# A change to a kernel

A Trainium2 kernel in raw Bass. Each change is traced through the code before it is run; then its result is given, and at the end why.

## The inputs

From the reference program:

~~~python
D_MODEL = 1024
BATCH = 1
SEQ = 256
DEPTH = 2
GRID_W = 64
CTX_LEN = 256
HEAD_DIM = 64
ATTN_WIDTH = D_MODEL // 2
N_Q_HEADS = ATTN_WIDTH // HEAD_DIM
N_KV_HEADS = N_Q_HEADS // 4
GQA_GROUP = N_Q_HEADS // N_KV_HEADS
KV_WIDTH = N_KV_HEADS * HEAD_DIM
POOL_WINDOWS = (2, 4, 8, 16)
N_POOL_GROUPS = len(POOL_WINDOWS)
POOL_WIDTH = D_MODEL // 4
POOL_GROUP = POOL_WIDTH // N_POOL_GROUPS
N_FOURIER_GROUPS = 4
FOURIER_WIDTH = D_MODEL // 4
FOURIER_GROUP = FOURIER_WIDTH // N_FOURIER_GROUPS
MIX_WIDTH = ATTN_WIDTH + POOL_WIDTH + FOURIER_WIDTH
Q_END = ATTN_WIDTH
K_END = Q_END + KV_WIDTH
KV_END = K_END + KV_WIDTH
POOL_END = KV_END + POOL_WIDTH
IN_WIDTH = POOL_END + FOURIER_WIDTH
D_FF = -(-8 * D_MODEL // (3 * 256)) * 256
Q_BLOCK = 128
ROPE_THETA = 10000.0
EPS = 1e-6
DEPTH_2 = 1
D_MIX = D_MODEL
D_ATT = D_MIX // 2
ATT_HEAD_DIM = 64
ATT_HEADS = D_ATT // ATT_HEAD_DIM
D_MLSTM = D_MIX - D_ATT
MLSTM_HEADS = 4
MLSTM_HEAD_DIM = D_MLSTM // MLSTM_HEADS
def setup_inputs(seed=0):
    out = dict(first_inputs(seed))
    for name, value in second_inputs(seed + 1).items():
        if name != "x":
            out[name + "_2"] = value
    return out
def setup_inputs(seed=0):
    import zlib
    import numpy as np
    out = dict(_drawn_inputs(seed))
    spreads = {}
    factors = {'b_ada': 2.732,
     'g_mix': 4.772,
     'g_ffn': 2.847,
     'q_gain': 8.0,
     'k_gain': 8.0,
     'pool_scale': 6.508,
     'b_ada_2': 3.596,
     'norm1_g_2': 8.0,
     'conv_b_2': 64.0,
     'attn_out_g_2': 8.0,
     'mlstm_out_g_2': 8.0,
     'norm2_g_2': 8.0,
     'b_rg_2': 8.0,
     'b_re_2': 34.337,
     'norm_f_g_2': 8.755}
    for name, (base, spread) in spreads.items():
        noise = np.random.default_rng([zlib.crc32(name.encode()), seed]).standard_normal(out[name].shape)
        drawn = base * np.exp(spread * noise) if base else spread * noise
        out[name] = jnp.asarray(drawn.astype(out[name].dtype))
    for name, factor in factors.items():
        out[name] = (out[name] * factor).astype(out[name].dtype)
    return out
~~~

## The kernel

This version passes the check below. Parts that the changes do not touch are left out, as marked.

~~~python
import numpy as np
import concourse.bass as bass
from concourse import mybir
F32 = mybir.dt.float32
F32R = mybir.dt.float32r
BF16 = mybir.dt.bfloat16
I32 = mybir.dt.int32
U32 = mybir.dt.uint32
ALU = mybir.AluOpType
ACT = mybir.ActivationFunctionType
AX = mybir.AxisListType
D = 1024
# ... lines 13 to 16 left out
N_EXP = 32
CAP = 32
N_EXTRA = 15
BATCH = 8
N_BLOCKS = N_EXP + N_EXTRA
# ... lines 22 to 101 left out
        self.slot, self.landed, self.fill, self.used, self.after = slot, landed, fill, None, None
# ... lines 103 to 114 left out
        load.after, self.inside[k] = self.inside[k], load
# ... lines 116 to 119 left out
        self.parts, self.n, self.N, self.out, self.pair, self.bank, self.after = parts, n, N, None, pair, None, None
def fm(ap, k):
    return ap.rearrange("p (k n) -> p k n", k=k)
def block_program(nc, A):
# ... lines 124 to 148 left out
    ONES = at("ONES", [128, 128], F32, oS + 3072)
# ... lines 150 to 154 left out
    EB = at("EB", [128, 8], F32, oS + 6784)
# ... lines 156 to 215 left out
    WS4 = at("WS4", [128, N_BLOCKS], F32, oZ + 7168)
    PW = at("PW", [128, 4, 128], F32, oG + 14 * KB)
    QW2 = at("QW2", [128, 4, N_BLOCKS], F32, oH + 31 * KB + 256)
# ... lines 219 to 226 left out
    SLOT = [at(f"SLOT{i}", [128, 2, 256], F32, oH + 16 * KB + 2 * KB * i) for i in range(2)]
# ... lines 228 to 237 left out
    PS = [nc.alloc_psum_tensor(f"ps{i}", [128, 512], F32) for i in range(8)]
# ... lines 239 to 261 left out
    s_rtp, s_rta, s_rtd, s_zero, s_close, s_g2, s_rs, d_nf = (
        sem(n) for n in ("s_rtp", "s_rta", "s_rtd", "s_zero", "s_close", "s_g2", "s_rs", "d_nf"))
# ... lines 264 to 266 left out
    s_cvt, s_warm, s_wd, s_gn = sem("s_cvt"), sem("s_warm"), sem("s_wd"), sem("s_gn")
# ... lines 268 to 459 left out
        tile.bank = out % 4 if out is not None else t % 4 if j < 0 else j if j < 4 else (j - 4) % 3 if j < N_IN2 else (j - N_IN2) % 4
        tile.after = last_in.get(tile.bank)
# ... lines 462 to 504 left out
    def dve_start(e):
        e.memset(ONES[:, :], 1.0).then_inc(s_init, 1)
        e.memset(WPF[:, :, :], 0.0).then_inc(s_init, 1)
        e.memset(EB[:, :], EPS).then_inc(s_init, 1)
# ... lines 509 to 516 left out
    def act_start(e):
# ... lines 518 to 523 left out
        e.activation(SC[:, :, 0:3], VEC[:, 0:24].rearrange("p (j k) -> p k j", j=3), ACT.Silu).then_inc(s_sc, 1)
# ... lines 525 to 681 left out
    def pe_first_sum(e, k):
        e.wait_ge(*square_done(0, k))
        e.matmul(PS[5][:, :], ONES[:, :], square_of(0, k)[:, :], start=(k == 0), stop=(k == KT - 1)).then_inc(s_sum, 1)
    def pe_sum(e, n, N):
        for c, (count, value) in enumerate(((s_acc, 5 * n), square_done(n, 6))):
            e.wait_ge(count, value)
            for s in range(STREAMS[n]):
                src = square_of(n, 6) if c else TMP[1]
                last = e.matmul(PS[5 - s][:, 0:256], ONES[:, :], src[:, stream(s)], start=(c == 0), stop=False)
            last.then_inc(s_sum, 1)
    def pe_last_sum(e, n):
        for s in range(STREAMS[n]):
# ... lines 694 to 697 left out
            e.matmul(PS[5 - s][:, 0:256], ONES[:, :], square_of(n, 7)[:, stream(s)], start=False, stop=True).then_inc(s_sum, 1)
    def act_warm(e, w):
        if w:
            e.wait_ge(s_warm, w)
        e.activation(EB[:, 1:2], ONES[:, 0:1], ACT.Ln).then_inc(s_warm, 1)
    def act_rstd(e, n, N, w):
# ... lines 704 to 706 left out
        for s, part in enumerate(parts):
            e.wait_ge(s_sum, summed(n, s))
            e.activation(rb[:, part], PS[5 - s][:, 0:part.stop - part.start], ACT.Ln, bias=EB[:, 0:1], scale=1.0 / D).then_inc(s_ln, 1)
# ... lines 710 to 933 left out
    def pe_linear(e, t0, n, xh, xl, ready, after=None, mid=None, begun=0):
# ... lines 935 to 945 left out
    def linear(split, e, t0, n, after=None, begun=0, then=None):
# ... lines 947 to 964 left out
    def act_linear(e, t0, n, after=None, begun=0, then=None):
        linear(act_split, e, t0, n, after, begun, then)
    def dve_linear(e, t0, n, after=None, begun=0, then=None):
# ... lines 968 to 993 left out
        elif j in (6, 7):
            dst, src = streams_in(ZP[j - 6], N // 256), src.rearrange("p (s n) -> p s n", n=256)
        elif j in (1, 8, 9):
# ... lines 997 to 1099 left out
    def act_head_root(e, i, queries):
# ... lines 1101 to 1104 left out
        e.activation(root, sums, ACT.Ln, bias=EB[0:128 if queries else 32, 0:1], scale=1.0 / 64).then_inc(s_kq, 1)
        e.wait_ge(s_kq, c + 1)
        e.activation(root, root, ACT.Exp, scale=-0.5).then_inc(s_kq, 1)
    def dve_head_pick(e, i):
# ... lines 1109 to 1112 left out
        for h in range(2):
            e.tensor_scalar(HPK[:, 64 * h:64 * h + 64], ONES[:, 0:64], HPR[:, h:h + 1], None, ALU.mult).then_inc(s_hpk, 1)
# ... lines 1115 to 1297 left out
        bank = PS[4]
# ... lines 1299 to 1527 left out
    for i in range(2):
        end = (32, 48)[i]
        for j in range(4):
            bank_free[first_of["out", i] + j] = (s_ex, end - 2) if j < 2 else (s_pt, end)
    def act_gu(e, i, half, j):
# ... lines 1533 to 1535 left out
        if j % 2 == 0:
# ... lines 1537 to 1539 left out
            e.activation(T, bank_of(t)[:, 0:N], ACT.Silu).then_inc(s_silu, 1)
# ... lines 1541 to 1712 left out
    def sp_positions(e):
        e.wait_ge(s_mx, MIXED[1])
        e.dma_start(POSI[:, :], A["positions_2"][0].partition_broadcast(128)).then_inc(d_two, 16)
        e.dma_start(EB[:, 2:4], A["k_two"][:, B_FREQ:B_FREQ + 2]).then_inc(d_two, 16)
        for j in range(2):
            e.dma_start(EB[0:4, 4 + j:5 + j], A["b_gate_2"][0][4 * j:4 * j + 4].rearrange("(h o) -> h o", o=1)).then_inc(d_two, 16)
# ... lines 1719 to 1726 left out
    def dve_angles(e):
# ... lines 1728 to 1730 left out
        e.tensor_scalar(ang, ang, EB[:, 2:3], None, ALU.mult).then_inc(s_tab, 1)
# ... lines 1732 to 1768 left out
        elif name in ("va", "v"):
# ... lines 1770 to 1790 left out
    def act_silu2(e, h):
        e.wait_ge(s_cvt, 6 * h + 6)
        for c in (h, 4 + h):
            e.activation(QK2[:, c, :], QK2[:, c, :], ACT.Silu).then_inc(s_cvs, 1)
# ... lines 1795 to 1806 left out
    def dve_gates(e):
        t = first_of["in2"] + 4
        e.wait_ge(s_mm, t + 1)
        for x, dst in enumerate((GI, GF)):
            e.tensor_scalar(dst[:, :], bank_of(t)[32 * x:32 * x + 4, 0:256], EB[0:4, 4 + x:5 + x], None, ALU.add).then_inc(s_gt, 1)
# ... lines 1812 to 1892 left out
    def dve_in2_end(e, j):
        if j == 6:
            dve_ada(e, 8)
        if j == 5:
            e.memset(QKM[:, :, 0:3], 0.0).then_inc(s_tab, 1)
            for h in range(4):
                e.tensor_scalar(SEL[:, h, :], ONES[0:4, :], ident[0:4, h:h + 1], None, ALU.mult).then_inc(s_tab, 1)
# ... lines 1900 to 1947 left out
    def act_gates(e):
# ... lines 1949 to 1953 left out
        e.activation(ab, ab, ACT.Ln, bias=ONES[0:4, 0:1]).then_inc(s_mla, 1)
# ... lines 1955 to 1972 left out
    def act_roots(e):
        e.wait_ge(s_hnm, 5)
        e.activation(RSA[:, :], PS[4][:, 0:256], ACT.Ln, bias=EB[:, 0:1], scale=1.0 / 64).then_inc(s_hln, 1)
# ... lines 1976 to 1979 left out
    def act_head_log(e, h):
        ss = ST[:, 8 + 2 * h:12 + 2 * h]
        e.wait_ge(s_hq, 2 * h + 4)
        e.activation(ss, ss, ACT.Ln, bias=EB[:, 0:1], scale=1.0 / 128).then_inc(s_hr, 1)
# ... lines 1984 to 1987 left out
    def dve_gate_sums(e):
        ones4 = ONES[0:4, 0:128]
# ... lines 1990 to 2078 left out
    def pe_state(e, h):
# ... lines 2080 to 2083 left out
        e.matmul(PS[3][:, 384:385], KW[:, h, :], ONES[:, 0:1], start=True, stop=True).then_inc(s_mc, 1)
    def pe_heads(e, h):
# ... lines 2086 to 2096 left out
        for c in range(2):
            sl = slice(128 * c, 128 * c + 128)
            last = e.matmul(PS[5][:, 256 + c:257 + c], SWt[:, h, sl], ONES[:, 0:1], start=True, stop=(c == 0))
# ... lines 2100 to 2155 left out
    def pe_router_rows(e):
# ... lines 2157 to 2159 left out
        e.matmul(PS[4][:, 256:292], ONES[:, :], TS[:, :], start=True, stop=True).then_inc(s_fp, 1)
# ... lines 2161 to 2213 left out
    def act_second(e):
# ... lines 2215 to 2227 left out
        def after(j):
            if j == 3:
                e.wait_ge(s_warm, 6)
                e.activation(EB[:, 1:2], ONES[:, 0:1], ACT.Sqrt).then_inc(s_warm, 1)
# ... lines 2232 to 2273 left out
            ap = ap.rearrange("p (a b c) -> p a b c", a=shape[0], b=shape[1])
        return ap
    LG, G8, MX, MXE = small(2, 36), small(2, 8), small(2, 8), small(2, 8)
    IX, IXE = small(2, 8), small(2, 8)
    EG, GW, GIF, OG, EP, E8 = small(2, 4), small(2), small(2), small(2, 4), small(2, 32), small(2, 8)
    R1, RD, WGT, IDF = small(2), small(2), small(2, 2), small(2, 2)
    AA, A01, PR = small(4, 32), small(2, 32), small(4, 32)
    PP, S0, S1b, BIG, GS, BLK, POS = (small(4) for _ in range(7))
    IND, XI, TX, BS, EIA = small(32), small(32), small(32), small(2, 32), small(32)
    GSB, PM = small(6, 4), small(N_BLOCKS)
    TJ = at("TJ", [128, 2, N_EXTRA, 32], F32, oG + 10 * KB)
    iota = TWO[:, B_IOTA:B_IOTA + 256]
    bmod = TWO[:, B_MOD:B_MOD + 128]
    w_src = (A["w1_2"][0], A["w3_2"][0], A["w2_2"][0])
    class Experts:
        def __init__(self, tag, base, n, rooms):
            self.base, self.n, self.rooms = base, n, rooms
            names = ("slot", "gath", "xg", "used", "u", "tu", "si", "h", "y", "st1", "st", "gb")
            (self.slot, self.gath, self.xg, self.used, self.u, self.tu, self.si, self.h, self.y, self.st1, self.st, self.gb) = (
                sem(f"s_{tag}_{name}") for name in names)
    LOADS = 6
    def expert_view(b, j):
        src = w_src[(0, 1, 0, 1, 2, 2)[j]]
        if j < 4:
            return src[b].rearrange("(p k) n -> p k n", k=8)[:, 4 * (j // 2):4 * (j // 2) + 4, :], 4
        return src[b][256 * (j - 4):256 * (j - 4) + 256].rearrange("(p k) n -> p k n", k=2), 2
    X0 = Experts("e", 0, N_EXP, [])
    MORE = ((o2 + 8320, (s_mld, 24)), *((oS + 6816 + 8 * KB * q, (s_mm, t2 + 2)) for q in range(3)), (oH + 8 * KB, (s_mm, t2 + 5)),
            (oG, (s_mm, N_TILES)), (oX, (s_rtp, 1)), (oX + 8 * KB, (s_rtp, 1)), (oZ + 8 * KB, (s_r5, 3)))
    ONCE = 4
    d_more = [sem(f"d_more{q}") for q in range(len(MORE))]
    R += [at(f"R{SLOTS + q}", [128, 2048], F32, off) for q, (off, _) in enumerate(MORE)]
    latest = {}
    for q in range(len(MORE)):
        latest[SLOTS + q] = Load(SLOTS + q, 0, None)
        latest[SLOTS + q].used = MORE[q][1]
    order = [(b, j) for b in range(N_EXP - 2) for j in range(LOADS)]
    order += [(N_EXP - 2 + x, j) for js in (range(4), range(4, 6)) for x in range(2) for j in js]
    def more_load(l, k):
        src, kn = expert_view(*order[l])
        landed_at = d_ring[k] if k < SLOTS else d_more[k - SLOTS]
        load = Load(k, latest[k].landed + 16, lambda e, k: e.dma_start(fm(R[k][:, :], kn), src).then_inc(landed_at, 16))
        load.after, latest[k] = latest[k], load
        load.used = (X0.used, l + 1)
        ring.loads.append(load)
        X0.rooms.append((k, landed_at, load.landed))
    d_halves = sem("d_halves")
    HALVES = [at(f"RH{x}", [128, 2, 512], F32, off) for x, off in enumerate((oG + 10 * KB, oZ + 16 * KB))]
    def halves_load(l):
        b, j = order[l]
        src, kn = expert_view(b, j)
        read_by = Load(SLOTS + len(MORE), 0, None)
        read_by.used = (s_rtp, 2)
        def fill(e, k):
            for x in range(2):
                e.dma_start(HALVES[x][:, :, :], src[:, 2 * x:2 * x + 2, :]).then_inc(d_halves, 16)
        load = Load(SLOTS + len(MORE), 32, fill)
        load.after, load.used = read_by, (X0.used, l + 1)
        ring.loads.append(load)
        X0.rooms.append((None, d_halves, 32))
        return l
    for k in range(SLOTS):
        latest[k] = ring.inside[k]
    by_split = sorted((k for k in range(SLOTS) if k not in (third.slot, fourth.slot)), key=lambda k: latest[k].used[1])
    places = by_split[:4] + [third.slot, by_split[4], SLOTS, by_split[5]] + list(range(SLOTS + 1, SLOTS + ONCE)) + [fourth.slot]
    places += by_split[6:] + list(range(SLOTS + ONCE, SLOTS + len(MORE)))
    for l, k in enumerate(places):
        more_load(l, k)
    in_halves = halves_load(len(places))
    turn = [k for k in places if k != SLOTS + ONCE]
    for l in range(in_halves + 1, LOADS * N_EXP):
        more_load(l, turn[(l - in_halves - 1) % len(turn)])
    gain_follows = ring.loads[-LOADS * (N_EXP - 8)]
    X1 = Experts("x", N_EXP, N_EXTRA, [(l % SLOTS, d_ring[l % SLOTS], latest[l % SLOTS].landed + 16 * (l // SLOTS + 1))
                                       for l in range(LOADS * N_EXTRA)])
    class Count:
        def __init__(self, n):
            self.n = n
        def up(self):
            self.n += 1
# ... lines 2354 to 2360 stand in the diff
    def sp_final_gain(e):
        e.wait_ge(s_rtp, SLOTS_MADE)
        e.dma_start(FG[0:1, :], A["norm_f_g_2"].unsqueeze(0)).then_inc(d_nf, 16)
    def act_router(e):
        e.wait_ge(s_r5, 3)
        e.activation(RS5, RS5, ACT.Sqrt).then_inc(s_root, 1)
        e.wait_ge(s_root, 1)
        for g in range(4):
            for a in range(2):
                e.activation(H2T[:, a, :].rearrange("t (k p) -> t p k", k=8)[:, 32 * g:32 * g + 32, :],
                             PS[g][:, 256 * a:256 * a + 256].rearrange("t (p k) -> t p k", k=8), ACT.Copy, scale=RS5[:, a:a + 1])\
                    .then_inc(s_rta, 1)
        e.wait_ge(s_rtp, 2)
        e.activation(G8T[:, :], PS[5][0:8, 0:128], ACT.Copy).then_inc(s_g2, 1)
        e.wait_ge(s_rtd, at_step["eg"])
        e.activation(EG, EG, ACT.Exp).then_inc(s_rta, 1)
        e.wait_ge(s_rtd, at_step["r1"])
        e.activation(R1, R1, ACT.Exp).then_inc(s_rta, 1)
    def pe_stay_warm(e, n):
        for _ in range(n):
            e.matmul(PS[4][:, 0:256], ident, iota, start=True, stop=True)
    def pe_router(e):
        e.wait_ge(s_fd, 6)
        pe_stay_warm(e, 4)
        e.wait_ge(s_rtd, at_step["logits"])
        e.transpose(PS[5][0:8, 0:128], MOD[:, 2, 40:48, V2], ident).then_inc(s_rtp, 1)
        pe_stay_warm(e, 7)
        pe_counts(e)
    def pe_second_gates(e):
        e.wait_ge(s_g2, 1)
        e.wait_ge(s_rtd, at_step["pp"])
        for j in range(2):
            last = e.matmul(PS[6][:, 128 * j:128 * j + 128], TWO[0:8, B_PICK + 128 * j:B_PICK + 128 * j + 128], G8T[:, :],
                            start=True, stop=True)
        last.then_inc(s_rtp, 1)
    def act_second_gates(e):
        e.wait_ge(s_rtp, 3)
        e.activation(G2Q[:, :], PS[6][:, 0:256], ACT.Copy).then_inc(s_g2, 1)
    def pe_counts(e):
        slt = TWO[:, B_SLT:B_SLT + 128]
        e.wait_ge(s_rtd, at_step["a01"])
        e.matmul(RANKS, slt, A01[:, :, :], start=True, stop=False)
        e.matmul(RANKS[:, 32:64], ONES[:, :], A01[:, 0, :], start=False, stop=True).then_inc(s_cnt, 1)
        e.matmul(TOTALS, ONES[:, :], A01[:, 0, :], start=True, stop=False)
        e.matmul(TOTALS, ONES[:, :], A01[:, 1, :], start=False, stop=True).then_inc(s_cnt, 1)
    def pe_slots(e):
# ... lines 2407 to 2413 stand in the diff
        last.then_inc(s_rtp, 1)
    def dve_router(e):
        c = Count(0)
        def top(src, mx, ix):
            e.wait_ge(s_rtd, c.n)
            for a in range(2):
                e.max(mx[:, a, :], src[:, a, :]).then_inc(s_rtd, c.up())
            for a in range(2):
                e.wait_ge(s_rtd, c.n - 1)
                e.max_index(ix[:, a, :].bitcast(U32), mx[:, a, :], src[:, a, :]).then_inc(s_rtd, c.up())
        e.wait_ge(s_rtp, 1)
        e.wait_ge(s_root, 1)
        for a in range(2):
            e.scalar_tensor_tensor(LG[:, a, :], PS[6 + a][:, 0:36], RS5[:, a:a + 1], CBR[:, :], ALU.mult, ALU.add).then_inc(s_rtd, c.up())
        at_step["logits"] = c.n
        e.memset(G8, -3.0e38).then_inc(s_rtd, c.up())
        e.wait_ge(s_rtd, c.n)
        e.tensor_copy(G8[:, :, 0:4], LG[:, :, 0:4]).then_inc(s_rtd, c.up())
        top(G8, MX, IX)
        e.wait_ge(s_rtd, c.n)
        e.tensor_copy(GIF, IX[:, :, 0].bitcast(U32)).then_inc(s_rtd, c.up())
        e.tensor_tensor(EG, LG[:, :, 0:4], MX[:, :, 0:1].to_broadcast([128, 2, 4]), ALU.subtract).then_inc(s_rtd, c.up())
        at_step["eg"] = c.n
        e.wait_ge(s_rtd, c.n)
        e.tensor_tensor(OG, iota[:, 0:4].unsqueeze(1).to_broadcast([128, 2, 4]), GIF.unsqueeze(2).to_broadcast([128, 2, 4]),
                        ALU.is_equal).then_inc(s_rtd, c.up())
        e.wait_ge(s_rtd, c.n)
        for a in range(2):
            e.tensor_tensor(EP[:, a, :].rearrange("p (j g) -> p j g", g=4), LG[:, a, 4:36].rearrange("p (g j) -> p j g", g=4),
                            OG[:, a, :].unsqueeze(1).to_broadcast([128, 8, 4]), ALU.mult).then_inc(s_rtd, c.up())
        e.wait_ge(s_rtd, c.n)
        e.tensor_reduce(E8, EP.rearrange("p a (j g) -> p a j g", g=4), AX.X, ALU.add).then_inc(s_rtd, c.up())
        top(E8, MXE, IXE)
        e.wait_ge(s_rtd, c.n)
        e.tensor_copy(IDF, IXE[:, :, 0:2].bitcast(U32)).then_inc(s_rtd, c.up())
        e.tensor_tensor(R1, MXE[:, :, 1], MXE[:, :, 0], ALU.subtract).then_inc(s_rtd, c.up())
        at_step["r1"] = c.n
        e.wait_ge(s_rtd, c.n)
        e.scalar_tensor_tensor(IDF, GIF.unsqueeze(2).to_broadcast([128, 2, 2]), 8.0, IDF, ALU.mult, ALU.add).then_inc(s_rtd, c.up())
        e.wait_ge(s_rtd, c.n)
        e.tensor_tensor(AA, iota[:, 0:32].unsqueeze(1).to_broadcast([128, 4, 32]),
                        IDF.rearrange("p a k -> p (a k)").unsqueeze(2).to_broadcast([128, 4, 32]), ALU.is_equal)\
            .then_inc(s_rtd, c.up())
        A4 = AA.rearrange("p (a k) n -> p a k n", a=2)
        e.wait_ge(s_rtd, c.n)
        e.tensor_tensor(A01, A4[:, :, 0, :], A4[:, :, 1, :], ALU.add).then_inc(s_rtd, c.up())
        at_step["a01"] = c.n
        dve_first_slots(e)
        e.wait_ge(s_cnt, 2)
        e.tensor_scalar(IND, TOTALS, -16.5, 1.0 / CAP, ALU.add, ALU.mult).then_inc(s_rtd, c.up())
        e.tensor_tensor(PR.rearrange("p (a k) n -> p a k n", a=2), A4,
                        RANKS.rearrange("p (a n) -> p a n", a=2).unsqueeze(2).to_broadcast([128, 2, 2, 32]), ALU.mult)\
            .then_inc(s_rtd, c.up())
        e.wait_ge(s_rtd, c.n)
        e.tensor_scalar(IND, IND, 12582912.0, None, ALU.add).then_inc(s_rtd, c.up())
        e.tensor_reduce(PP, PR, AX.X, ALU.add).then_inc(s_rtd, c.up())
        at_step["pp"] = c.n
        e.wait_ge(s_rtd, c.n)
        e.tensor_scalar(IND, IND, 12582912.0, 0.0, ALU.subtract, ALU.max).then_inc(s_rtd, c.up())
        e.tensor_scalar(BIG, PP, -15.5, 1.0 / CAP, ALU.add, ALU.mult).then_inc(s_rtd, c.up())
        e.wait_ge(s_rtd, c.n)
        e.tensor_tensor_scan(TX, ONES[:, 0:32], IND, 0.0, ALU.mult, ALU.add).then_inc(s_rtd, c.up())
        e.tensor_scalar(BIG, BIG, 12582912.0, None, ALU.add).then_inc(s_rtd, c.up())
        e.wait_ge(s_rtd, c.n)
        e.tensor_tensor(XI, TX, IND, ALU.subtract).then_inc(s_rtd, c.up())
        e.tensor_scalar(BIG, BIG, 12582912.0, None, ALU.subtract).then_inc(s_rtd, c.up())
        e.tensor_copy(EIA[:, 30:31], TX[:, 31:32]).then_inc(s_rtd, c.up())
        e.wait_ge(s_rtd, c.n)
        e.scalar_tensor_tensor(BS[:, 1, :], XI, float(N_EXP - 1), iota[:, 0:32], ALU.add, ALU.subtract).then_inc(s_rtd, c.up())
        e.scalar_tensor_tensor(POS, BIG, float(-CAP), PP, ALU.mult, ALU.add).then_inc(s_rtd, c.up())
        e.wait_ge(s_rtd, c.n)
        e.tensor_tensor(PR, AA, BS[:, 1, :].unsqueeze(1).to_broadcast([128, 4, 32]), ALU.mult).then_inc(s_rtd, c.up())
        e.wait_ge(s_rtd, c.n)
        e.tensor_reduce(S1b, PR, AX.X, ALU.add).then_inc(s_rtd, c.up())
        e.tensor_tensor(BLK, BIG, IDF.rearrange("p a k -> p (a k)"), ALU.add).then_inc(s_rtd, c.up())
        e.wait_ge(s_rtd, c.n)
        e.scalar_tensor_tensor(S1b, BIG, 1.0, S1b, ALU.min, ALU.mult).then_inc(s_rtd, c.up())
        e.wait_ge(s_rtd, c.n)
        e.tensor_tensor(BLK, BLK, S1b, ALU.add).then_inc(s_rtd, c.up())
        e.wait_ge(s_rtd, c.n)
        e.scalar_tensor_tensor(GS, BLK, float(CAP), POS, ALU.mult, ALU.add).then_inc(s_rtd, c.up())
        e.wait_ge(s_rtd, c.n)
        for g in range(6):
            e.tensor_scalar(GSB[:, g, :], GS, float(-BATCH * CAP * g), None, ALU.add).then_inc(s_rtd, c.up())
        e.wait_ge(s_rta, 10)
        e.tensor_scalar(RD, R1, 1.0, None, ALU.add).then_inc(s_rtd, c.up())
        e.tensor_reduce(GW, EG, AX.X, ALU.add).then_inc(s_rtd, c.up())
        e.wait_ge(s_rtd, c.n)
        e.tensor_tensor(GW, GW, RD, ALU.mult).then_inc(s_rtd, c.up())
        e.wait_ge(s_rtd, c.n)
        e.reciprocal(WGT[:, :, 0], GW).then_inc(s_rtd, c.up())
        e.wait_ge(s_rtd, c.n)
        e.tensor_tensor(WGT[:, :, 1], WGT[:, :, 0], R1, ALU.mult).then_inc(s_rtd, c.up())
        e.tensor_scalar(PM, iota[:, 0:N_BLOCKS], float(CAP), TWO[:, B_PMOD:B_PMOD + 1], ALU.mult, ALU.add).then_inc(s_rtd, c.up())
        e.wait_ge(s_rtd, c.n)
        for q in range(4):
            e.tensor_scalar(PW[:, q, :], bmod, POS[:, q:q + 1], None, ALU.is_equal).then_inc(s_rtd, c.up())
            e.tensor_scalar(QW2[:, q, :], iota[:, 0:N_BLOCKS], BLK[:, q:q + 1], WGT[:, q // 2, q % 2:q % 2 + 1], ALU.is_equal,
                            ALU.mult).then_inc(s_rtd, c.up())
# ... lines 2513 to 2520 stand in the diff
        c = Count(at_step["end"])
        number = iota[:, 0:N_EXTRA].unsqueeze(2).to_broadcast([128, N_EXTRA, 32])
        def by_expert(ap):
            return ap.unsqueeze(1).to_broadcast([128, N_EXTRA, 32])
        e.tensor_tensor(TJ[:, 0, :, :], number, by_expert(XI), ALU.is_ge).then_inc(s_rtd, c.up())
        e.tensor_tensor(TJ[:, 1, :, :], by_expert(TX), number, ALU.is_gt).then_inc(s_rtd, c.up())
        e.tensor_scalar(EIA[:, 15:30], iota[:, 0:N_EXTRA], EIA[:, 30:31], None, ALU.is_lt).then_inc(s_rtd, c.up())
        e.wait_ge(s_rtd, c.n)
        e.tensor_tensor(TJ[:, 0, :, :], TJ[:, 0, :, :], TJ[:, 1, :, :], ALU.mult).then_inc(s_rtd, c.up())
        e.wait_ge(s_rtd, c.n)
        e.tensor_tensor(TJ[:, 0, :, :], TJ[:, 0, :, :], by_expert(iota[:, 0:32]), ALU.mult).then_inc(s_rtd, c.up())
        e.wait_ge(s_rtd, c.n)
        e.tensor_reduce(EIA[:, 0:15], TJ[:, 0, :, :], AX.X, ALU.add).then_inc(s_rtd, c.up())
        e.wait_ge(s_rtd, c.n)
        e.tensor_copy(INTS[:, 0:31], EIA[:, 0:31]).then_inc(s_ints, 1)
    FIRST = 2 * CAP
    def dve_first_slots(e):
        n = FIRST // CAP
        first = SLOT[0][:, :, 0:FIRST].rearrange("p a (n r) -> p a n r", n=n)
        rank = RANKS.rearrange("p (a n) -> p a n", a=2)[:, :, 0:n]
        e.wait_ge(s_cnt, 1)
        for a in range(2):
            e.tensor_tensor(first[:, a], iota[:, 0:CAP].unsqueeze(1).to_broadcast([128, n, CAP]),
                            rank[:, a].unsqueeze(2).to_broadcast([128, n, CAP]), ALU.is_equal).then_inc(s_fs, 1)
        for a in range(2):
            e.wait_ge(s_fs, a + 1)
            e.tensor_tensor(first[:, a], first[:, a], A01[:, a, 0:n].unsqueeze(2).to_broadcast([128, n, CAP]), ALU.mult)\
                .then_inc(X0.slot, 1)
    def dve_slot_columns(e, X, B, c0, c1, n0):
        S, g, cols = SLOT[B % 2], X.base // BATCH + B, slice(c0, c1)
        for a in range(2):
            e.tensor_scalar(S[:, a, cols], iota[:, cols], GSB[:, g, 2 * a:2 * a + 1], None, ALU.is_equal).then_inc(X.slot, 1)
        e.wait_ge(X.slot, n0 + 2)
        for a in range(2):
            e.scalar_tensor_tensor(S[:, a, cols], iota[:, cols], GSB[:, g, 2 * a + 1:2 * a + 2], S[:, a, cols], ALU.is_equal, ALU.add)\
                .then_inc(X.slot, 1)
    def less(X, n):
        return n - 2 if X is X0 else n
    def slots_written(X, B):
        return 4 * B + (2 if X is X0 else 0)
    def dve_slots(e, X, B):
        if B >= 2:
            e.wait_ge(X.gath, less(X, 8 * (B - 1)))
        dve_slot_columns(e, X, B, 0, 256, slots_written(X, B))
    def gather_bank(B, k):
        return PS[4 + k % 4] if B == 0 else PS[7]
    def pe_gather(e, X, B, k):
        e.wait_ge(X.slot, slots_written(X, B) + 4)
        x = less(X, 8 * B + k)
        if B or k >= 4:
            e.wait_ge(X.xg, x if B else x - 3)
        for a in range(2):
            last = e.matmul(gather_bank(B, k)[:, 0:256], H2T[:, a, 128 * k:128 * k + 128], SLOT[B % 2][:, a, :], start=(a == 0),
                            stop=(a == 1))
        last.then_inc(X.gath, 1)
    def act_gather(e, X, B, k):
        e.wait_ge(X.gath, less(X, 8 * B + k) + 1)
        if B >= 2:
            e.wait_ge(X.used, LOADS * (8 * (B - 2) + 7) + 4)
        elif X is X0:
            e.wait_ge(X.used, 2 * LOADS)
        act_scaled(e, B, k, slice(0, 256), gather_bank(B, k)[:, 0:256]).then_inc(X.xg, 1)
    def pe_first_gather(e):
        e.wait_ge(s_rta, 8)
        e.wait_ge(X0.slot, 2)
        for k in range(KT):
            if k == 4:
                e.wait_ge(s_g2, 1)
            for a in range(2):
                last = e.matmul(PS[4 + k // 4][:, FIRST * (k % 4):FIRST * (k % 4) + FIRST], H2T[:, a, 128 * k:128 * k + 128], SLOT[0][:, a, 0:FIRST],
                                start=(a == 0), stop=(a == 1))
            if k % 4 == 3:
                last.then_inc(X0.gath, 1)
    def act_scaled(e, B, k, cols, src):
        return e.activation(XG[B % 2][:, k, cols], src, ACT.Identity, bias=SGX[:, 1, k:k + 1], scale=SGX[:, 0, k:k + 1])
    def act_first_gather(e):
        e.wait_ge(s_fd, 7)
        for k in range(KT):
            if k % 4 == 0:
                e.wait_ge(X0.gath, k // 4 + 1)
# ... lines 2601 to 2606 stand in the diff
        e.wait_ge(X0.xg, 2 + p)
        e.wait_ge(s_g2, 2)
        for x in range(2):
            k = 2 * p + x
            for a in range(2):
                last = e.matmul(PS[7][:, n * x:n * x + n], H2T[:, a, 128 * k:128 * k + 128], SLOT[0][:, a, FIRST:256], start=(a == 0),
                                stop=(a == 1))
        last.then_inc(X0.gath, 1)
    def act_rest_gather(e, p):
        n = 256 - FIRST
        e.wait_ge(X0.gath, 3 + p)
        for x in range(2):
            last = act_scaled(e, 0, 2 * p + x, slice(FIRST, 256), PS[7][:, n * x:n * x + n])
        last.then_inc(X0.xg, 1)
    def step_of(X, b, j):
        return order.index((b, j)) if X is X0 else LOADS * b + j
    def landed(e, X, b, j):
        slot, count, value = X.rooms[step_of(X, b, j)]
        e.wait_ge(count, value)
        if slot is None:
            return lambda k: HALVES[k // 2][:, k % 2, :]
        w = fm(R[slot][:, :], 4 if j < 4 else 2)
        return lambda k: w[:, k, :]
    def pe_gate_up(e, X, b):
        first = X is X0 and b == 0
        e.wait_ge(X.xg, 1 if first else 2 if X is X0 and b < 2 else less(X, 8 * (b // BATCH) + 8))
        if b:
            e.wait_ge(X.u, b)
        x = XG[b // BATCH % 2][:, :, CAP * (b % BATCH):CAP * (b % BATCH) + CAP]
        for hf in range(2):
            if first and hf:
                e.wait_ge(X.xg, 2)
            w = [landed(e, X, b, 2 * hf), landed(e, X, b, 2 * hf + 1)]
            for k in range(4):
                for g in range(4):
                    mm = e.matmul(PS[4][32 * g:32 * g + 32, 0:256], x[:, 4 * hf + k, :], w[g // 2](k)[:, 256 * (g % 2):256 * (g % 2) + 256],
                                  start=(hf == 0 and k == 0), stop=(hf == 1 and k == 3))
                    if k == 3 and g % 2:
                        mm.then_inc(X.used, 1)
    def act_gate_up(e, X, b):
        e.wait_ge(X.used, step_of(X, b, 3) + 1)
        if b >= 2:
            e.wait_ge(X.tu, b - 1)
        e.activation(U[b % 2][:, :].rearrange("p (k m) -> p m k", k=2), PS[4][:, 0:256].rearrange("p (m k) -> p m k", k=2), ACT.Copy)\
            .then_inc(X.u, 1)
    def pe_turned(e, X, b):
# ... lines 2653 to 2660 stand in the diff
    def turned_part(which):
        return PS[5][:, 0:256].rearrange("p (c w h s) -> p c w h s", c=2, w=2, h=2)[:, :, which, :, :]
    def by_chunk(ap):
        return ap.rearrange("p (h c) s -> p c h s", c=2)
    def act_hidden(e, X, b):
        e.wait_ge(X.tu, b + 1)
        if b:
            e.wait_ge(X.h, b)
        e.activation(by_chunk(SIL[:, :, :]), turned_part(0), ACT.Silu).then_inc(X.si, 1)
    def dve_hidden(e, X, b):
        e.wait_ge(X.si, b + 1)
        if b >= 2:
            e.wait_ge(X.used, LOADS * (b - 1))
        e.tensor_tensor(by_chunk(HT[b % 2][:, :, :]), turned_part(1), by_chunk(SIL[:, :, :]), ALU.mult).then_inc(X.h, 1)
    def pe_down(e, X, b):
# ... lines 2676 to 2681 stand in the diff
                for g in range(4):
                    mm = e.matmul(PS[6][32 * g:32 * g + 32, 0:256], HT[b % 2][:, 2 * hf + k, :], w(k)[:, 256 * g:256 * g + 256],
                                  start=(hf == 0 and k == 0), stop=(hf == 1 and k == 1))
            mm.then_inc(X.used, 1)
    def dve_down(e, X, b):
        e.wait_ge(X.used, step_of(X, b, 5) + 1)
        if b >= 2:
            e.wait_ge(X.gb, b - 1)
        e.scalar_tensor_tensor(Y[b % 2][:, :], PS[6][:, 0:256], WS4[:, X.base + b:X.base + b + 1], G2Q[:, :], ALU.mult, ALU.mult)\
            .then_inc(X.y, 1)
    def dve_places(e, X, b):
        T, p = SB_T[b % 3], PM[:, X.base + b:X.base + b + 1]
        if b >= 3:
            e.wait_ge(X.gb, b - 2)
        e.tensor_scalar(T[:, :], GSR[:, 0, :], p, None, ALU.is_equal).then_inc(X.st1, 1)
        e.wait_ge(X.st1, b + 1)
        e.scalar_tensor_tensor(T[:, :], GSR[:, 1, :], p, T[:, :], ALU.is_equal, ALU.add).then_inc(X.st, 1)
    def pe_back(e, X, b):
        if b < 0:
            return
        e.wait_ge(X.y, b + 1)
        e.wait_ge(X.st, b + 1)
        for a in range(2):
            for g in range(4):
                r = slice(32 * g, 32 * g + 32)
                last = e.matmul(PS[g][:, 256 * a:256 * a + 256], SB_T[b % 3][r, 128 * a:128 * a + 128], Y[b % 2][r, :], start=False,
                                stop=False, skip_group_check=True)
        last.then_inc(X.gb, 1)
    def batches(X):
        return -(-X.n // BATCH)
    def gathers(X, b):
# ... lines 2713 to 2718 stand in the diff
        e.wait_ge(d_nf, 16)
        if h:
            e.wait_ge(s_g2, 2 + h)
        e.matmul(PS[7][:, :], ONES[0:1, :], FG[0:1, 512 * h:512 * h + 512], start=True, stop=True).then_inc(s_gn, 1)
    def act_final_gain(e, h):
        e.wait_ge(s_gn, h + 1)
        e.activation(NFB[:, 512 * h:512 * h + 512], PS[7][:, :], ACT.Copy).then_inc(s_g2, 1)
    def pe_experts(e, X, stop):
        if X is X0:
            pe_first_gather(e)
        else:
            for k in range(8):
                pe_gather(e, X, 0, k)
        for b in range(stop):
# ... lines 2733 to 2745 stand in the diff
                pe_final_gain(e, GAIN_IN.index(b))
            pe_down(e, X, b)
    def pe_last(e):
        pe_gate_up(e, X0, LAST - 1)
        pe_back(e, X0, LAST - 2)
        pe_turned(e, X0, LAST - 1)
        pe_gate_up(e, X0, LAST)
        pe_turned(e, X0, LAST)
        pe_down(e, X0, LAST - 1)
        pe_back(e, X0, LAST - 1)
        pe_down(e, X0, LAST)
    def act_experts(e, X, stop):
        if X is X0:
            act_first_gather(e)
        else:
            for k in range(8):
                act_gather(e, X, 0, k)
        for b in range(stop):
# ... lines 2764 to 2774 stand in the diff
                act_final_gain(e, GAIN_IN.index(b))
    def act_last(e):
        act_gate_up(e, X0, LAST - 1)
        act_hidden(e, X0, LAST - 1)
        act_gate_up(e, X0, LAST)
        act_hidden(e, X0, LAST)
    def dve_block(e, X, b):
        dve_places(e, X, b)
        dve_hidden(e, X, b)
        dve_down(e, X, b)
    def dve_experts(e, X, stop):
        if X is X1:
            dve_slots(e, X, 0)
        else:
            e.wait_ge(s_rtd, at_step["end"])
# ... lines 2790 to 2798 stand in the diff
            b, j = l // LOADS, l % LOADS
            if l >= SLOTS:
                e.wait_ge(X1.used, l - SLOTS + 1)
            if j == 0:
                regs[b] = (e.value_load(INTS[0:1, b:b + 1], min_val=0, max_val=N_EXP - 1),
                           e.value_load(INTS[0:1, 15 + b:16 + b], min_val=0, max_val=1))
            expert, on = regs[b]
            src = w_src[(0, 1, 0, 1, 2, 2)[j]][bass.ds(expert, 1)]
            if j < 4:
                v, kn = src.rearrange("a (p k) n -> p (a k) n", k=8)[:, 4 * (j // 2):4 * (j // 2) + 4, :], 4
            else:
                v, kn = src[:, 256 * (j - 4):256 * (j - 4) + 256, :].rearrange("a (p k) n -> p (a k) n", k=2), 2
            e.dma_start(fm(R[l % SLOTS][:, :], kn), v, cond=on).then_inc(d_ring[l % SLOTS], 16)
        for k in range(SLOTS):
            e.wait_ge(d_ring[k], latest[k].landed + 16 * len(range(k, LOADS * N_EXTRA, SLOTS)))
    def where_crowded(e, alone, crowded):
        e.wait_ge(s_ints, 1)
        more = e.value_load(INTS[0:1, 30:31], min_val=0, max_val=N_EXTRA)
        with e.If(more > 0):
            crowded(e)
        with e.Else():
            alone(e)
    def pe_alone(e):
        pe_last(e)
        e.wait_ge(X0.y, LAST + 1)
        e.wait_ge(X0.st, LAST + 1)
        for g in range(4):
            r = slice(32 * g, 32 * g + 32)
            for a in range(2):
                last = e.matmul(PS[g][:, 256 * a:256 * a + 256], SB_T[LAST % 3][r, 128 * a:128 * a + 128], Y[LAST % 2][r, :],
                                start=False, stop=(a == 1), skip_group_check=True)
            last.then_inc(s_close, 1)
    def pe_crowded(e):
        pe_last(e)
        pe_back(e, X0, LAST)
        e.wait_ge(X0.gb, N_EXP)
        pe_experts(e, X1, N_EXTRA)
        pe_back(e, X1, N_EXTRA - 1)
        e.wait_ge(s_zero, 1)
        for g in range(4):
            e.matmul(PS[g][:, :], ZERO[:, 0:128], ZERO[:, :], start=False, stop=True, skip_group_check=True).then_inc(s_close, 1)
    def act_alone(e):
        act_last(e)
        act_final(e, X0, N_EXP)
    def act_crowded(e):
        act_last(e)
        e.wait_ge(X0.gb, N_EXP)
        act_experts(e, X1, N_EXTRA)
        act_final(e, X1, N_EXTRA)
    def dve_last(e):
        for b in (LAST - 1, LAST):
            dve_places(e, X0, b)
            dve_hidden(e, X0, b)
        for b in (LAST - 1, LAST):
            dve_down(e, X0, b)
    def dve_alone(e):
        dve_last(e)
        dve_final(e)
    def dve_crowded(e):
        dve_last(e)
        e.wait_ge(X0.gb, N_EXP)
        dve_experts(e, X1, N_EXTRA)
        dve_final(e)
    def sp_alone(e):
        e.wait_ge(s_fo, 5)
        e.dma_start(A["out"][0][0:128, :], OUT[:, 0, :]).then_inc(d_out, 16)
        e.wait_ge(d_out, 32)
    def sp_crowded(e):
        e.wait_ge(X0.gb, N_EXP)
        sp_extras(e)
        sp_alone(e)
    def act_final(e, X, n):
        e.wait_ge(X.si, n)
        e.activation(EB[:, 1:2], ONES[:, 0:1], ACT.Sqrt).then_inc(s_fr, 1)
        for g in range(4):
            e.wait_ge(s_close, g + 1)
            for a in range(2):
                e.activation(JUNK[2 * g + a][:, :], PS[g][:, 256 * a:256 * a + 256], ACT.Square, accum_out=SS[:, a, g:g + 1])\
                    .then_inc(s_fsq, 1)
        e.wait_ge(s_rs, 3)
# ... lines 2879 to 3012 left out
~~~

## The check

Each version is built for the chip and then run in the instruction-level simulator with its race detector on. The run must end, and the outputs must be finite and agree with the reference within bounds. A version can fail by a data race, a semaphore race, a deadlock, NaN or inf, wrong values, a read of memory that it has not written, or a refusal by the build. The simulator fills memory that was never written with NaN and refuses most reads of bytes that still belong to an earlier tile.

## Change 1, to the kernel above

~~~diff
--- before.py
+++ after.py
@@ -2354,7 +2354,7 @@
             return 1
     at_step = {}
     SLOTS_MADE = 4
-    RANKS, TOTALS = PS[7][:, 0:64], PS[6][:, 0:32]
+    RANKS, TOTALS, BY_BLOCK = PS[7][:, 0:64], PS[6][:, 0:32], PS[4][:, 384:384 + N_BLOCKS]
     def pool_router(e):
         e.wait_ge(s_m2l, 8)
         e.memset(ZERO[:, :], 0.0).then_inc(s_zero, 1)
@@ -2407,7 +2407,7 @@
         e.wait_ge(s_rtd, at_step["dg"])
         e.wait_ge(s_g2, 2)
         for q in range(4):
-            e.matmul(PS[5][:, 0:N_BLOCKS], PW[:, q, :], QW2[:, q, :], start=(q == 0), stop=(q == 3))
+            e.matmul(BY_BLOCK, PW[:, q, :], QW2[:, q, :], start=(q == 0), stop=(q == 3))
         for q in range(4):
             c = 256 * (q % 2) + 128 * (q // 2)
             last = e.matmul(PS[6][:, c:c + 128], ONES[:, :], DG[:, q, :], start=True, stop=True)
@@ -2513,8 +2513,9 @@
             e.tensor_scalar(DG[:, q, :], ident, GS[:, q:q + 1], None, ALU.mult).then_inc(s_rtd, c.up())
         at_step["dg"] = c.n
         dve_slot_columns(e, X0, 0, FIRST, 256, 2)
+        dve_hidden(e, X0, 0)
         e.wait_ge(s_rtp, 4)
-        e.tensor_copy(WS4[:, :], PS[5][:, 0:N_BLOCKS]).then_inc(s_rtd, c.up())
+        e.tensor_copy(WS4[:, :], BY_BLOCK).then_inc(s_rtd, c.up())
         e.tensor_copy(GSR[:, :, :], PS[6][:, :].rearrange("p (k n) -> p k n", k=2)).then_inc(s_rtd, c.up())
         at_step["end"] = c.n
     def dve_extras(e):
@@ -2601,6 +2602,8 @@
             last = act_scaled(e, 0, k, slice(0, FIRST), PS[4 + k // 4][:, FIRST * (k % 4):FIRST * (k % 4) + FIRST])
             if k % 4 == 3:
                 last.then_inc(X0.xg, 1)
+        e.wait_ge(s_warm, 7)
+        e.activation(EB[:, 1:2], ONES[:, 0:1], ACT.Silu).then_inc(s_warm, 1)
     def pe_rest_gather(e, p):
         n = 256 - FIRST
         e.wait_ge(X0.slot, 6)
@@ -2653,8 +2656,6 @@
         e.wait_ge(X.u, b + 1)
         if b:
             e.wait_ge(X.h, b)
-        elif X is X0:
-            e.wait_ge(s_rtd, at_step["end"])
         for q in range(2):
             last = e.transpose(PS[5][:, 128 * q:128 * q + 128], U[b % 2][:, 128 * q:128 * q + 128], ident)
         last.then_inc(X.tu, 1)
@@ -2676,6 +2677,8 @@
         e.wait_ge(X.h, b + 1)
         if b:
             e.wait_ge(X.y, b)
+        elif X is X0:
+            e.wait_ge(s_rtd, at_step["end"])
         for hf in range(2):
             w = landed(e, X, b, 4 + hf)
             for k in range(2):
@@ -2713,6 +2716,8 @@
         if X is X0 and b < BATCH:
             return [(1, k) for k in ((), (), (0, 1), (2, 3), (4,), (5,), (6,), (7,))[b]]
         return [(b // BATCH + 1, b % BATCH)] if b // BATCH + 1 < batches(X) else []
+    def rests(X, b):
+        return ((0,), (1, 2, 3))[b] if X is X0 and b < 2 else ()
     LAST = N_EXP - 1
     GAIN_IN = (26, 27)
     def pe_final_gain(e, h):
@@ -2733,13 +2738,12 @@
             pe_gate_up(e, X, b)
             if X is X0 and b == 0:
                 pe_second_gates(e)
-                pe_slots(e)
-            if X is X0 and b < 2:
-                pe_rest_gather(e, 2 * b)
             pe_back(e, X, b - 1)
             pe_turned(e, X, b)
-            if X is X0 and b < 2:
-                pe_rest_gather(e, 2 * b + 1)
+            if X is X0 and b == 0:
+                pe_slots(e)
+            for p in rests(X, b):
+                pe_rest_gather(e, p)
             for B, k in gathers(X, b):
                 pe_gather(e, X, B, k)
             if X is X0 and b in GAIN_IN:
@@ -2764,11 +2768,9 @@
             act_gate_up(e, X, b)
             if X is X0 and b == 0:
                 act_second_gates(e)
-            if X is X0 and b < 2:
-                act_rest_gather(e, 2 * b)
             act_hidden(e, X, b)
-            if X is X0 and b < 2:
-                act_rest_gather(e, 2 * b + 1)
+            for p in rests(X, b):
+                act_rest_gather(e, p)
             for B, k in gathers(X, b):
                 act_gather(e, X, B, k)
             if X is X0 and b in GAIN_IN:
@@ -2790,9 +2792,15 @@
         for b in range(stop):
             if b == 4 and X is X0:
                 dve_extras(e)
+            first = X is X0 and b == 0
+            if first:
+                dve_places(e, X, b)
             if b % BATCH == 0 and b // BATCH + 1 < batches(X):
                 dve_slots(e, X, b // BATCH + 1)
-            dve_block(e, X, b)
+            if first:
+                dve_down(e, X, b)
+            else:
+                dve_block(e, X, b)
     def sp_extras(e):
         regs = {}
         for l in range(LOADS * N_EXTRA):
~~~

### Trace

1. The diff, hunk by hunk.
- H1: new name `BY_BLOCK = PS[4][:, 384:431]` (`N_BLOCKS` = 47).
- H2: the `PW`·`QW2` group in `pe_slots` writes `BY_BLOCK` instead of `PS[5][:, 0:47]`.
- H3: `dve_router` gains `dve_hidden(e, X0, 0)`; `WS4` is copied from `BY_BLOCK`.
- H4: `act_first_gather` gains `wait_ge(s_warm, 7)` and a Silu into `EB[:, 1:2]` that increments `s_warm`.
- H5: `pe_turned` loses the wait `s_rtd >= at_step["end"]` for X0, b = 0.
- H6: `pe_down` gains that wait.
- H7: `rests` gives (0,) for b = 0 and (1, 2, 3) for b = 1.
- H8, H9: PE and ACT orders follow `rests`; `pe_slots` moves behind `pe_turned(0)`.
- H10: `dve_experts` for X0, b = 0 runs `dve_places`, `dve_slots`, `dve_down`.

2. New streams for X0.
- PE: first_gather, gate_up(0), second_gates, turned(0), slots, rest(0), down(0), gate_up(1), back(0), turned(1), rest(1..3), down(1).
- ACT: first_gather, warm Silu, gate_up(0), second_gates, hidden(0), rest(0), gate_up(1), hidden(1), rest(1..3).
- DVE: DG ("dg"), slot columns, hidden(0), `s_rtp >= 4`, WS4 copy, GSR copy ("end"), places(0), slots(1), down(0), places(1), hidden(1), down(1).

3. Is there a cycle in trip 0? `dve_hidden(0)` needs `si >= 1`. `act_hidden(0)` needs `tu >= 1`. `pe_turned(0)` needs `u >= 1` only. `act_gate_up(0)` needs `used >= 4`, given by `pe_gate_up(0)`. `pe_second_gates` needs "pp", which DVE passes before hidden(0). `pe_slots` needs "dg" and `s_g2 >= 2`, both earlier in their streams. `s_rtp` counts 1 (earlier), 2 (`pe_router`), 3 (second gates), 4 (slots), equal to `SLOTS_MADE`. `pe_rest_gather(0)` needs `slot >= 6` and `xg >= 2`, both supplied. `pe_down(0)` needs `h >= 1` and "end". The chain has no loop.

4. Trips 1, 2 and later. `pe_gate_up(1)` waits `xg >= 2`, `u >= 1`. `pe_rest_gather(p)` waits `xg >= 2 + p` and makes `gath` 3 + p; `act_rest_gather(p)` waits `gath >= 3 + p` and makes `xg` 3 + p. For p = 1, 2, 3 they alternate up to `xg` = 6. `pe_gate_up(2)` waits `less(X0, 8)` = 6, which agrees. `dve_hidden(0)` is still issued once, so `h` counts as before. From b = 2 on, and for X1, both loops are unchanged.

5. Bank 4, writes to `BY_BLOCK`. `act_gate_up(0)` reads `PS[4][:, 0:256]`. PE has waited `u >= 1` in `pe_turned(0)` before it issues `pe_slots`, so that read is complete. The first-gather reads of `PS[4]` lie behind `xg >= 1`. The `start=True` clears bits only, as the Trainium skill's page "PSUM — Partial Sum Buffer" states, and the gate_up(0) group is already closed and read. Columns 384:431 lie inside the bank and all 128 partitions are written.

6. Bank 4, the DVE read of `BY_BLOCK`. It follows `s_rtp >= 4`. Could `pe_gate_up(1)` write bank 4 during the copy? `pe_down(0)` precedes it on PE and waits `s_rtd >= at_step["end"]`, a count that includes the WS4 copy. Is the count met by the right increments? `dve_hidden` increments `X.h`, so "end" is unchanged and only DVE increments `s_rtd`. `act_gate_up(1)` reads after gate_up(1). Bank 4 is ordered throughout.

7. Bank 5, with H5's wait removed. `pe_turned(0)` writes `PS[5][:, 0:256]`. Earlier readers are ACT's first gather (k = 4..7) and the `G8T` copy. PE waited `xg >= 2` in `pe_gate_up(0)` and `s_g2 >= 1` in `pe_first_gather`. The removed wait guarded the WS4 read of bank 5, which has left. ACT's Silu read and DVE's read are ordered by `si >= 1`; `pe_turned(1)` waits `h >= 1`.

8. Bank 6. `pe_slots` writes all 512 columns after `s_g2 >= 2` (G2Q copied) and "dg" (LG and TOTALS reads). The GSR copy reads it; `pe_down(0)` overwrites only after "end". Before the change that order came from `pe_turned(0)`; H6 restores it.

9. Bank 7. `pe_rest_gather(0)` writes columns 0:384 over `RANKS`. It waits `slot >= 6`: the first two increments follow `dve_first_slots`, the rest follow "dg", after the `PR` read, which DVE itself waited on through `s_rtd`. Each later rest waits for ACT's read by `xg`. `pe_gather(1, 0)` at b = 2 waits `xg >= 6`.

10. `dve_hidden(0)` moved earlier: do `HT[0]` and `SIL` alias something still live? It now writes `HT[0]` before `pe_slots` is known to have read `PW`, `QW2` and `DG`, and `act_hidden(0)`, `pe_turned(0)` no longer follow "end". DVE's write follows all its own router steps up to "dg". `act_hidden(0)` follows `pe_second_gates`, hence only "pp". The offsets of `HT`, `SIL`, `DG` and `GSR` are left out, so overlap with `PW`, `QW2`, `DG` cannot be tested from the printed lines.

11. H10: `dve_places(0)` reads `GSR` and `PM` behind `e.wait_ge(s_rtd, at_step["end"])` in `dve_experts`. `dve_slots(X0, 1)` waits `slot >= 8` inside and writes `SLOT[1]`, bytes oH + 18 KiB to oH + 20 KiB; it now runs after places(0) rather than before, with `SB_T` offsets left out. `dve_down(0)` waits `used >= 6` and reads `WS4` behind "end". It reads `G2Q`, ordered through `s_g2 >= 2` on PE and `s_rtp >= 4`.

12. H4, the count: does `s_warm` reach 7? `act_second` waits `s_warm >= 6` and then increments, which gives 7, provided the counter stands at exactly 6 there. Every printed increment of `s_warm` comes from ACT, each behind a wait on the previous value. No printed increment lies between that Sqrt and `act_first_gather`. The wait for 7 is therefore met by the Sqrt and orders the two writes of `EB[:, 1:2]`. The calls of `act_warm` are left out.

13. H4, the next writer of `EB[:, 1:2]`. `act_final` does `wait_ge(X.si, n)` and then the Sqrt into the same column. No instruction waits `s_warm >= 8`. Is the Silu ordered before it? `si >= n` shows that a later ACT instruction has completed. The same PSUM page of the Trainium skill calls ScalarE's queue strict FIFO, which is a statement on issue, and it does not state completion order for that engine. Before the change the pair (Sqrt in `act_second`, Sqrt in `act_final`) was likewise joined with no printed wait on 7, but lines between are left out, so this is no proof. Hundreds of ACT instructions and many PE round trips separate the two writes; a `si` increment issued after the Silu has been waited on by ACT itself. This is a residual risk of a reported race, with no certain fault shown.

14. Legality of H4: Silu on ScalarE, fp32 SBUF operands `[128, 1]`; `ONES` is written in `dve_start`. Neighbours `act_scaled` and `act_gate_up` touch neither byte. No space is added.

15. Weighing. No deadlock, count mismatch or bank conflict follows from the printed lines. The riskiest new access is the DVE read of `BY_BLOCK` in bank 4 against `pe_gate_up(1)`, closed by `e.wait_ge(s_rtd, at_step["end"])` in `pe_down`. Among the open points are the unseen offsets of `HT` and `SIL` (step 10) and the Silu write (step 13); either would show as a data race. The forecast is a pass.

Verdict before the run: it passes the check (chance of passing: 72 in 100).

### Result

The version passed the check. It also gave the right result on a Trainium2 chip.

## Why change 1 passed

A near version failed with a data race:

~~~text
PsumBankConflict: PSUM bank conflict (core 0): DVE READ(ps7) and the earlier PE WRITE(ps7) both use PSUM bank 7, partitions 0-31, and nothing orders them: the earlier instruction is PE instruction #5904 and engine DVE is only synchronized with PE instructions through #5900.
Prior Instruction I-12270 :  PE Matmult out=[dt.float32@ps7_set+192:[[512, 128], [1, 192]]] in=[dt.float32@SLOT0_181_set+320:[[512, 128], [1, 192]], dt.float32@H2T_174_set+1152:[[2048, 128], [1, 128]]] start_tensor_calc=False stop_tensor_calc=True tile_size=(128, 128) tile_position=(0, 0)  update:S[s_e_gath]++1
[cut]
~~~

From that version to this one:

~~~diff
--- before.py
+++ after.py
@@ -2355,5 +2355,5 @@
     at_step = {}
     SLOTS_MADE = 4
-    RANKS, TOTALS, BY_BLOCK = PS[7][:, 0:64], PS[6][:, 0:32], PS[7][:, 384:384 + N_BLOCKS]
+    RANKS, TOTALS, BY_BLOCK = PS[7][:, 0:64], PS[6][:, 0:32], PS[4][:, 384:384 + N_BLOCKS]
     def pool_router(e):
         e.wait_ge(s_m2l, 8)
~~~

The risky new access is `BY_BLOCK`. It needs a bank that PE leaves alone between `pe_slots` and DVE's `e.tensor_copy(WS4[:, :], BY_BLOCK)`. That copy waits only for `s_rtp >= 4`, the end of `pe_slots`. PE then issues `pe_rest_gather(e, 0)`, which waits on `X0.slot`, `X0.xg` and `s_g2`; none of these follows the copy. It writes `PS[7][:, 0:384]`.

The near version placed `BY_BLOCK` at `PS[7][:, 384:384 + N_BLOCKS]`, in disjoint columns of the same bank. The message names I-12270, a matmul at `ps7_set+192` of 192 columns that increments `s_e_gath`, which matches the last matmul of `pe_rest_gather`. The DVE read is cut from the message, but the one line that differs moves `BY_BLOCK`, and the `WS4` copy is its only reader. The gap from #5900 to #5904 also equals the four matmuls of `pe_rest_gather(e, 0)` that follow `pe_slots`. The rule is in the message and in the Trainium skill's page "PSUM — Partial Sum Buffer": two engines on one bank and quadrant collide even at different addresses, so the guard goes by bank.

In `PS[4]` the next PE write after `pe_slots` is `pe_gate_up` for b = 1. It is issued behind `pe_down` for b = 0, which holds `e.wait_ge(s_rtd, at_step["end"])`, a count that includes the copy. ACT's earlier read of bank 4 is covered by `e.wait_ge(X.u, b + 1)` in `pe_turned`. In the passing version no printed line has DVE read bank 7 after the `RANKS` reads.

The trace in hindsight. Step 6 decided it: bank 4's next writer sits behind the wait on `at_step["end"]`. Step 9 covered bank 7, where the near version broke.

Step 10 (offsets of `HT`, `SIL`, `DG`, `GSR`), step 11 (offsets of `SB_T`) and step 12 (calls of `act_warm`) rested on left-out lines. The run ended, so `s_warm` reached 7, and the detector reported no overlap for steps 10 and 11. The second suspicion, step 13's Silu write to `EB[:, 1:2]` with no printed wait for 8, stands in the passing version and drew no report. The correct chip result covers that run only.

To carry over. When a small matmul result moves into spare columns of a PSUM bank, list every PE write to that bank, in any columns, from the producing matmul to the other engine's read, and find the wait on that read ahead of the first such write that the read does not itself wait for.
